# A change to a kernel

A Trainium2 kernel in Tile. Each change is traced through the code before it is run; then its result is given, and at the end why.

## The inputs

From the reference program:

~~~python
D_MODEL = 1024
BATCH = 1
SEQ = 1024
DEPTH = 2
GRID_W = 64
CTX_LEN = 256
N_HEADS_A = 4
DH_A = 64
DV_A = 2 * DH_A
WIDTH_A = N_HEADS_A * DV_A
N_HEADS_B = 4
DK_B = 64
DV_B = 64
WIDTH_BK = N_HEADS_B * DK_B
WIDTH_B = N_HEADS_B * DV_B
FN_GROUPS = 4
FN_GROUP_DIM = 64
WIDTH_C = FN_GROUPS * FN_GROUP_DIM
MIX_WIDTH = WIDTH_A + WIDTH_B + WIDTH_C
PROJ_SIZES = (WIDTH_A, WIDTH_A, WIDTH_A, WIDTH_BK, WIDTH_BK, WIDTH_BK, WIDTH_B, WIDTH_B, WIDTH_C)
PROJ_WIDTH = 3 * WIDTH_A + 3 * WIDTH_BK + 2 * WIDTH_B + WIDTH_C
D_FF = 2816
CONV_W = 3
Q_BLOCK = 128
CHUNK = 64
ROPE_BASE = 10000.0
EPS = 1e-6
kernel_name = 'hybrid_diffattn_hgrn2_fnet_convffn_dit'
_drawn_inputs = setup_inputs
def setup_inputs(seed: int = 0) -> dict:
    key = jax.random.key(seed)
    ks = jax.random.split(key, 20)
    f32 = jnp.float32
    def nrm(k, shape, s):
        return s * jax.random.normal(k, shape, f32)
    return {
        'x': nrm(ks[0], (BATCH, SEQ, D_MODEL), 1.0),
        'c': nrm(ks[1], (BATCH, D_MODEL), 1.0),
        'ctx': nrm(ks[2], (BATCH, CTX_LEN, D_MODEL), 1.0),
        'c_ctx': nrm(ks[3], (D_MODEL,), 1.0),
        'w_ada': nrm(ks[4], (DEPTH, D_MODEL, 6 * D_MODEL), 0.5 * D_MODEL ** -0.5),
        'b_ada': nrm(ks[5], (DEPTH, 6 * D_MODEL), 0.02),
        'norm1_w': 1.0 + nrm(ks[6], (DEPTH, D_MODEL), 0.05),
        'norm2_w': 1.0 + nrm(ks[7], (DEPTH, D_MODEL), 0.05),
        'w_in': nrm(ks[8], (DEPTH, D_MODEL, PROJ_WIDTH), D_MODEL ** -0.5),
        'lam_qk': nrm(ks[9], (DEPTH, 4, DH_A), 0.1),
        'subln_w': 1.0 + nrm(ks[10], (DEPTH, DV_A), 0.05),
        'lb_param': nrm(ks[11], (DEPTH, 2, WIDTH_BK), 0.5),
        'hgrn_norm_w': 1.0 + nrm(ks[12], (DEPTH, DV_B), 0.05),
        'w_fnet': nrm(ks[13], (DEPTH, WIDTH_C, WIDTH_C), WIDTH_C ** -0.5),
        'w_out': nrm(ks[14], (DEPTH, MIX_WIDTH, D_MODEL), MIX_WIDTH ** -0.5),
        'w_up': nrm(ks[15], (DEPTH, D_MODEL, 2 * D_FF), D_MODEL ** -0.5),
        'conv_w': jnp.array([0.0, 1.0, 0.0], f32)[None, :, None] + nrm(ks[16], (DEPTH, CONV_W, 2 * D_FF), 0.2),
        'conv_b': nrm(ks[17], (DEPTH, 2 * D_FF), 0.02),
        'w_down': nrm(ks[18], (DEPTH, D_FF, D_MODEL), D_FF ** -0.5),
        'final_norm_w': 1.0 + nrm(ks[19], (D_MODEL,), 0.05),
    }
def setup_inputs(seed=0):
    import zlib
    import numpy as np
    out = dict(_drawn_inputs(seed))
    spreads = {}
    factors = {'norm1_w': 2.907,
     'lam_qk': 8.0,
     'subln_w': 4.249,
     'hgrn_norm_w': 8.0,
     'conv_b': 6.539,
     'norm2_w': 4.65}
    for name, (base, spread) in spreads.items():
        noise = np.random.default_rng([zlib.crc32(name.encode()), seed]).standard_normal(out[name].shape)
        drawn = base * np.exp(spread * noise) if base else spread * noise
        out[name] = __import__('jax').numpy.asarray(drawn.astype(out[name].dtype))
    for name, factor in factors.items():
        out[name] = (out[name] * factor).astype(out[name].dtype)
    return out
~~~

## The kernel

This version passes the check below. Parts that the changes do not touch are left out, as marked.

~~~python
import math
from contextlib import ExitStack
import concourse.bass as bass
import concourse.tile as tile
from concourse import mybir
from concourse._compat import with_exitstack
F32 = mybir.dt.float32
BF16 = mybir.dt.bfloat16
F32R = mybir.dt.float32r
AF = mybir.ActivationFunctionType
ALU = mybir.AluOpType
AX = mybir.AxisListType
PSUM = bass.MemoryType.PSUM
P = 128
D = 1024
KD = D // P
CTX = 256
LAT = 1024
T = CTX + LAT
DEPTH = 2
NH = 4
DH = 64
CH = 64
NLEV = 7
SG = 256
EB, AHEAD, PC = 2, 1, 1
DFF = 2816
NF = DFF // P
EPS = 1e-6
LAT_CH = [(256, 512), (768, 512)]
CTX_CH = [(0, 256)]
SM = {}
_n = 0
for _l in range(DEPTH):
    for _name, _w in (("b_ada", 48), ("n1", 8), ("n2", 8), ("cw", 132), ("cb", 44), ("sub", 1), ("hg", 1), ("lb", 4)):
        SM[_name, _l] = _n
        _n += _w
SM["fin"] = _n
SM["c"] = _n + 8
NSM = _n + 24
CST = {}
# ... lines 42 to 45 left out
NCST = _n
ROPE_ORDER = [*range(0, 16), *range(32, 48), *range(16, 32), *range(48, 64)]
W_TILES = [*range(8), *range(12, 18), *range(20, 24)]
WT = {n: i for i, n in enumerate(W_TILES)}
def segs(chunks):
    return [(t0 + a, SG) for t0, n in chunks for a in range(0, n, SG)]
def cap(t, off, *dims):
    a = t[:, :] if len(t.shape) == 2 else t
    return bass.AP(a.tensor, a.offset + off, [list(a.ap[0])] + [list(d) for d in dims])
@with_exitstack
def backbone(ctx: ExitStack, tc: tile.TileContext, xt, cvec, wada, wada0, win, winv, wout, wup, wdown, wfn,
             small, lam4, cst, rope, dft, chm, out, dbg=None):
    nc = tc.nc
    V, S, G, PE, DMA = nc.vector, nc.scalar, nc.gpsimd, nc.tensor, nc.sync
    cp = ctx.enter_context(tc.tile_pool(name="const", bufs=1))
    wp = ctx.enter_context(tc.tile_pool(name="w", bufs=3))
    dp = ctx.enter_context(tc.tile_pool(name="dram", bufs=1, space=bass.MemoryType.DRAM))
    cs = cp.tile([P, NCST], F32, name="cs")
    sm = cp.tile([P, NSM], F32, name="sm")
    DMA.dma_start(out=sm, in_=small)
    DMA.dma_start(out=cs, in_=cst)
    def C(name):
        o, w = CST[name]
        return cs[:, o:o + w]
    ident, ones, bdiag = C("id"), C("ones"), C("bd")
    eps_t = cp.tile([P, 1], F32, name="eps_t")
    V.memset(eps_t, EPS)
    one_t = cp.tile([P, 1], F32, name="one_t")
    V.memset(one_t, 1.0)
    vd = [dp.tile([3, T, 256], F32, name=f"vd{l}") for l in range(DEPTH)]
    pj = [dp.tile([NH, 2, P, T], F32, name=f"pj{l}") for l in range(DEPTH)]
    ud = [dp.tile([2, P, T], F32, name=f"ud{l}") for l in range(DEPTH)]
    mgd = [dp.tile([8, P, T], F32, name=f"mgd{l}") for l in range(DEPTH)]
    xsd = dp.tile([KD, P, T], F32, name="xsd")
    csd = dp.tile([2, D], F32, name="csd")
    mod = [[cp.tile([P, 48], F32, name=f"mod{l}_{s}") for s in range(2)] for l in range(DEPTH)]
    scl = [[cp.tile([P, 16], F32, name=f"scl{l}_{s}") for s in range(2)] for l in range(DEPTH)]
    nlam = cp.tile([P, DEPTH], F32, name="nlam")
    subw = cp.tile([P, DEPTH], F32, name="subw")
    lbt = cp.tile([P, 3, 4], F32, name="lbt")
    def mark(label):
        if dbg is not None:
            dbg(label)
    def modcol(l, s, part, k):
        return mod[l][s][:, part * 8 + k: part * 8 + k + 1]
    def load_w(src, n=1024):
        raw = wp.tile([P, 1024], F32, tag="wr", bufs=2, name="wr")
        DMA.dma_start(out=raw[:, :n], in_=src)
        hi = wp.tile([P, 1024], F32R, tag="wh", name="wh")
        S.copy(out=hi[:, :n], in_=raw[:, :n])
        lo = wp.tile([P, 1024], F32R, tag="wl", bufs=2, name="wl")
        G.tensor_tensor(out=lo[:, :n], in0=raw[:, :n], in1=hi[:, :n], op=ALU.subtract)
        return hi, lo
    def terms3(kw):
        first, second = [], []
        for w, c, h in kw:
            first += [(w[0][:, c:c + P], h[0]), (w[0][:, c:c + P], h[1])]
            second.append((w[1][:, c:c + P], h[0]))
        return first + second
    def ada_tiles(pool, l, s, tiles, cb, eng_of, bufs=2):
        for n in tiles:
            raw = pool.tile([P, D], F32, tag="adaw", bufs=bufs, name="adaw")
            DMA.dma_start(out=raw, in_=wada[l, n])
            for si in s:
                acc = mod[l][si][:, n:n + 1]
                junk = pool.tile([P, D], F32, tag="adaj", bufs=1, name="adaj")
                if eng_of() is V:
                    V.scalar_tensor_tensor(out=junk, in0=raw, scalar=1.0, in1=cb[si], op0=ALU.mult, op1=ALU.mult, accum_out=acc)
                else:
                    G.tensor_tensor(out=junk, in0=raw, in1=cb[si], op=ALU.mult)
                    S.activation(out=junk, in_=junk, func=AF.Copy, accum_out=acc)
    def ada_start(pool, psp):
        row = pool.tile([2, D], F32, tag="crow", bufs=1, name="crow")
        DMA.dma_start(out=row, in_=cvec)
        S.activation(out=row, in_=row, func=AF.Silu)
        DMA.dma_start(out=csd, in_=row)
        ct = pool.tile([P, KD, 2], F32, tag="ct", bufs=1, name="ct")
        silu = S.activation(out=ct, in_=sm[:, SM["c"]:SM["c"] + 16].rearrange("p (k s) -> p k s", s=2), func=AF.Silu)
        with tc.issue_after(silu.ins):
            S.preload_act_table_set("natural_log_exp_and_others")
        for i in range(8):
            n0 = (i // 2) * 2 + (i % 2) * 8
            w = pool.tile([P, KD, 256], F32, tag="adaw", bufs=3, name="adaw")
            DMA.dma_start(out=w, in_=wada0[i])
            ps = psp.tile([2, 256], F32, tag="ada", bufs=2, name="adap")
            for k in range(KD):
                PE.matmul(ps, lhsT=ct[:, k, :], rhs=w[:, k, :], start=(k == 0), stop=(k == KD - 1))
            r = pool.tile([2, 256], F32, tag="adar", bufs=2, name="adar")
            S.copy(out=r, in_=ps)
            tp = psp.tile([P, 2, 2], F32, tag="adat", bufs=2, name="adat")
            for j in range(2):
                PE.transpose(tp[:, j, :], r[:, j * P:(j + 1) * P], ident[0:2, 0:2])
            o = SM["b_ada", 0] + n0
            for s in range(2):
                V.tensor_tensor(out=mod[0][s][:, n0:n0 + 2], in0=tp[:, :, s], in1=sm[:, o:o + 2], op=ALU.add)
                if i % 2:
                    mod_scale(0, s, 0, n0 - 8, n0 - 6)
    def ada_quarters(pool, l, s, tiles):
        part = pool.tile([P, len(s), 4, len(tiles)], F32, tag=f"part{len(s)}{len(tiles)}", bufs=1, name="part")
        for q in range(4):
            cb = []
            for si in s:
                t = pool.tile([P, 256], F32, tag=f"cq{si}", bufs=1, name="cq")
                DMA.dma_start(out=t, in_=csd[si, q * 256:(q + 1) * 256].partition_broadcast(P))
                cb.append(t)
            for i, n in enumerate(tiles):
                raw = pool.tile([P, 256], F32, tag="adaq", bufs=2, name="adaq")
                DMA.dma_start(out=raw, in_=wada[l, n, :, q * 256:(q + 1) * 256])
                for si in s:
                    junk = pool.tile([P, 256], BF16, tag="adaj", bufs=1, name="adaj")
                    V.scalar_tensor_tensor(out=junk, in0=raw, scalar=1.0, in1=cb[si], op0=ALU.mult, op1=ALU.mult,
                                           accum_out=part[:, si, q, i:i + 1])
                yield
        n0, n1 = tiles[0], tiles[-1] + 1
        for si in s:
            m = mod[l][si][:, n0:n1]
            V.tensor_tensor(out=m, in0=part[:, si, 0], in1=part[:, si, 1], op=ALU.add)
            for q in (2, 3):
                V.tensor_tensor(out=m, in0=m, in1=part[:, si, q], op=ALU.add)
            mod_bias(l, si, n0, n1)
    def load_c(pool, n):
        cb = []
        for s in range(n):
            t = pool.tile([P, D], F32, tag=f"cb{s}", bufs=1, name="cb")
            DMA.dma_start(out=t, in_=csd[s].partition_broadcast(P))
            cb.append(t)
        return cb
    def mod_bias(l, s, n0, n1):
        o = SM["b_ada", l]
        V.tensor_tensor(out=mod[l][s][:, n0:n1], in0=mod[l][s][:, n0:n1], in1=sm[:, o + n0:o + n1], op=ALU.add)
    def mod_scale(l, s, which, k0=0, k1=KD):
        o = SM["n1" if which == 0 else "n2", l]
        part = 1 if which == 0 else 4
        V.scalar_tensor_tensor(out=scl[l][s][:, which * 8 + k0:which * 8 + k1], in0=mod[l][s][:, part * 8 + k0:part * 8 + k1],
                               scalar=1.0, in1=sm[:, o + k0:o + k1], op0=ALU.add, op1=ALU.mult)
    def ranges(with_ctx):
        return [(256, 1024, 0)] + ([(0, 256, 1)] if with_ctx else [])
    class Rstd:
        def __init__(self, with_ctx, acc, tmp):
            self.lo = 0 if with_ctx else CTX
            self.with_ctx, self.acc, self.tmp, self.n = with_ctx, acc, tmp, 0
        def add(self, x, chunks=None):
            r = slice(self.lo, T)
            if self.n == 0:
                S.activation(out=self.acc[:, r], in_=x[:, r], func=AF.Square)
            else:
                sq = self.tmp()
                S.activation(out=sq[:, r], in_=x[:, r], func=AF.Square)
                V.tensor_tensor(out=self.acc[:, r], in0=self.acc[:, r], in1=sq[:, r], op=ALU.add)
            self.n += 1
        def finish(self, psp, tags=("gl", "gc"), nbuf=(3, 2)):
            acc = self.acc
            pl = psp.tile([P, 1024], F32, tag=tags[0], bufs=nbuf[0], name="ssl")
            for i, (t0, n) in enumerate(LAT_CH):
                PE.matmul(pl[:, i * 512:i * 512 + n], lhsT=ones, rhs=acc[:, t0:t0 + n], start=True, stop=True)
            if self.with_ctx:
                pc = psp.tile([P, 256], F32, tag=tags[1], bufs=nbuf[1], name="ssc")
                PE.matmul(pc, lhsT=ones, rhs=acc[:, 0:256], start=True, stop=True)
            for t0, n, s in ranges(self.with_ctx):
                S.activation(out=acc[:, t0:t0 + n], in_=(pl if s == 0 else pc), func=AF.Ln, scale=1.0 / D, bias=eps_t)
                S.activation(out=acc[:, t0:t0 + n], in_=acc[:, t0:t0 + n], func=AF.Exp, scale=-0.5)
            return acc
    def modulated(xs, rs, l, which, with_ctx, tmp, hp):
        lo = 0 if with_ctx else CTX
        hs = []
        for k in range(KD):
            t = tmp()
            hh = hp.tile([P, T], F32R, tag=f"hh{k}", name="hh")
            hl = hp.tile([P, T], F32R, tag=f"hl{k}", name="hl")
            for t0, n, s in ranges(with_ctx):
                r = slice(t0, t0 + n)
                bias = modcol(l, s, 0 if which == 0 else 3, k)
                V.scalar_tensor_tensor(out=t[:, r], in0=xs[k][:, r], scalar=scl[l][s][:, which * 8 + k:which * 8 + k + 1], in1=rs[:, r],
                                       op0=ALU.mult, op1=ALU.mult)
                if k % 2 == 0:
# ... lines 221 to 224 left out
            if k % 2:
                S.copy(out=hh[:, lo:], in_=t[:, lo:])
                G.tensor_tensor(out=hl[:, lo:], in0=t[:, lo:], in1=hh[:, lo:], op=ALU.subtract)
            hs.append((hh, hl))
        return hs
    def mixers(l, hs, hpool, xsrc, ada):
        last = l == DEPTH - 1
        lo = 256 if last else 0
        both = LAT_CH + CTX_CH
        qch = LAT_CH if last else both
        epool = tc.tile_pool(name=f"stage{l}", bufs=2, side="right")
        ep = epool.__enter__()
        with tc.tile_pool(name=f"psg{l}", bufs=3, space=PSUM) as psg:
            def gemm(nt, chunks, evac):
                w = load_w(win[l, nt])
                for t0, n in chunks:
                    ps = psg.tile([P, 512], F32, tag="g", name="g")
                    for i, (a, b) in enumerate(terms3([(w, k * P, hs[k]) for k in range(KD)])):
                        PE.matmul(ps[:, :n], lhsT=a, rhs=b[:, t0:t0 + n], start=(i == 0), stop=(i == 3 * KD - 1))
                    evac(ps[:, :n], t0, n)
            def gemm_v(j):
                ws = [load_w(winv[l, j, i]) for i in range(2)]
                terms = []
                for i, w in enumerate(ws):
                    for k in range(4):
                        for wi, hi in ((0, 0), (0, 1), (1, 0)):
                            terms.append((wi, hs[i * 4 + k][hi], w[wi][:, k * 256:(k + 1) * 256]))
                terms.sort(key=lambda x: x[0])
                for i in range(T // P):
                    ps = psg.tile([P, 512], F32, tag="g", name="gv")
                    for m, (_, a, b) in enumerate(terms):
                        PE.matmul(ps[:, :256], lhsT=a[:, i * P:(i + 1) * P], rhs=b, start=(m == 0), stop=(m == len(terms) - 1))
                    st = ep.tile([P, 512], F32, tag="st", name="st")
                    S.copy(out=st[:, :256], in_=ps[:, :256])
                    DMA.dma_start(out=vd[l][j, i * P:(i + 1) * P, :], in_=st[:, :256])
            def spill(dst):
                def f(ps, t0, n):
                    st = ep.tile([P, 512], F32, tag="st", name="st")
                    S.copy(out=st[:, :n], in_=ps)
                    DMA.dma_start(out=dst[:, t0:t0 + n], in_=st[:, :n])
                return f
            def head(h):
                gemm(4 + h, both, spill(pj[l][h, 0]))
                gemm(h, qch, spill(pj[l][h, 1]))
            with tc.tile_pool(name=f"psx{l}", bufs=5, space=PSUM) as psx:
                with tc.tile_pool(name=f"hgrn{l}", bufs=1, side="right") as gp:
# ... lines 271 to 282 left out
                zpools = [tc.tile_pool(name=f"za{l}", bufs=1, side="right")]
                zps = [zpools[0].__enter__()]
                rpool = tc.tile_pool(name=f"rope{l}", bufs=2, side="right")
                rpp = rpool.__enter__()
                zls = {}
                def ztiles(i):
                    zl = zps[i].tile([P, 2, T], F32R, tag="zl", name="zl")
                    V.memset(zl[64:128, 0, :].bitcast(F32), 0.0)
                    V.memset(zl[0:64, 1, :].bitcast(F32), 0.0)
                    zls[i] = zl
                rows = (slice(0, 64), slice(64, 128))
                def late(h):
                    zk = zps[h % 2].tile([P, 2, T], F32R, tag="zk", name="zk")
                    zq = zps[h % 2].tile([P, 2, T], F32R, tag="zq", name="zq")
                    zl = zls[h % 2]
                    for isq in range(2):
                        for t0, n in (qch if isq else CTX_CH + LAT_CH):
                            cs_ = slice(t0, t0 + n)
                            raw = rpp.tile([P, 512], F32, tag="raw", bufs=1, name="raw")
                            DMA.dma_start(out=raw[:, :n], in_=pj[l][h, isq, :, cs_])
                            if t0 >= CTX:
                                rp = rpp.tile([P, 2, 512], F32, tag="rp", bufs=1, name="rp")
                                DMA.dma_start(out=rp, in_=rope[:, :, t0 - CTX:t0 - CTX + n])
                                rot = rpp.tile([P, 512], F32, tag="rot", bufs=1, name="rot")
                                for b in range(4):
                                    DMA.dma_start(out=rot[b * 32:b * 32 + 32, :], in_=pj[l][h, isq, (b ^ 1) * 32:(b ^ 1) * 32 + 32, cs_])
                                V.tensor_tensor(out=raw, in0=raw, in1=rp[:, 0, :], op=ALU.mult)
                                G.tensor_tensor(out=rot, in0=rot, in1=rp[:, 1, :], op=ALU.mult)
                                V.tensor_tensor(out=raw, in0=raw, in1=rot, op=ALU.add)
                            hi = rpp.tile([P, 512], F32R, tag="hi", bufs=1, name="hi")
                            lw = rpp.tile([P, 512], F32R, tag="lw", bufs=1, name="lw")
                            scale = DH ** -0.5 if isq else 1.0
                            S.activation(out=hi[:, :n], in_=raw[:, :n], func=AF.Copy, scale=scale)
                            V.scalar_tensor_tensor(out=lw[:, :n], in0=raw[:, :n], scalar=scale, in1=hi[:, :n], op0=ALU.mult, op1=ALU.subtract)
                            for c in range(2):
                                r, ro = rows[c], rows[1 - c]
                                to = [(zq, r, hi), (zq, ro, hi), (zl, r, lw)] if isq else [(zk, r, hi), (zk, ro, lw)]
                                for z, rr, part in to:
                                    DMA.dma_start(out=z[rr, c, cs_].bitcast(F32), in_=part[r, :n].bitcast(F32))
                    return zk, zq, zl
                mark("fnet")
                with tc.tile_pool(name=f"fnet{l}", bufs=1, side="right") as fp:
                    fnet(l, fp, psx, not last)
                    mark("fill2")
                    ztiles(0)
                    zs = [late(0)]
                    head(3)
                    gemm_v(1)
                hpool.__exit__(None, None, None)
        zpools.append(tc.tile_pool(name=f"zb{l}", bufs=1, side="right"))
        zps.append(zpools[1].__enter__())
        ztiles(1)
        MA = (4, 5, 6)
        with tc.tile_pool(name=f"mga{l}", bufs=len(MA), side="left") as mga:
            with tc.tile_pool(name=f"att{l}", bufs=2, side="left") as ap, tc.tile_pool(name=f"psa{l}", bufs=2, space=PSUM) as pst:
                mark("att")
                attention(l, ap, zs, lambda h: zs.append(late(h)), pst)
                mark("mga")
                ms = load_merge(l, MA, mga, last)
            zpools[1].__exit__(None, None, None)
            rpool.__exit__(None, None, None)
            zpools[0].__exit__(None, None, None)
            epool.__exit__(None, None, None)
            xpool = tc.tile_pool(name=f"x{l + 1}", bufs=1, side="right")
            xp = xpool.__enter__()
            xs = [xp.tile([P, T], F32, tag=f"x{k}", name="xs") for k in range(KD)]
            mark("wout")
            MB = (7, 0, 1, 2, 3)
            npool = tc.tile_pool(name=f"ns{l}", bufs=1, side="right")
            np_ = npool.__enter__()
            norm = Rstd(not last, np_.tile([P, T], F32, tag="acc", name="acc"), lambda: np_.tile([P, T], F32, tag="sq", bufs=2, name="sq"))
            with tc.tile_pool(name=f"mgb{l}", bufs=len(MB), side="left") as mgb, tc.tile_pool(name=f"psw{l}", bufs=8, space=PSUM) as psg:
                with tc.tile_pool(name=f"ada{l}", bufs=1, side="left") as pre:
                    mark("ada")
                    ada(pre)
                    mark("wout")
                    ms += load_merge(l, MB, mgb, last)
                    wout_all(l, xs, ms, psg, xsrc, last, norm)
        return xs, xpool, norm, npool
    def load_merge(l, ks, mgp, last):
        ms = []
        for k in ks:
            mh = mgp.tile([P, T], F32R, tag="mh", name="mh")
            ml = mgp.tile([P, T], F32R, tag="ml", name="ml")
            for t0, n in LAT_CH + ([] if last else CTX_CH):
                raw = mgp.tile([P, 512], F32, tag="mraw", bufs=2, name="mraw")
                DMA.dma_start(out=raw[:, :n], in_=mgd[l][k, :, t0:t0 + n])
                S.copy(out=mh[:, t0:t0 + n], in_=raw[:, :n])
                G.tensor_tensor(out=ml[:, t0:t0 + n], in0=raw[:, :n], in1=mh[:, t0:t0 + n], op=ALU.subtract)
            ms.append((k, (mh, ml)))
        return ms
    def wout_all(l, xs, ms, psg, xsrc, last, norm):
        lo = 256 if last else 0
        for d in range(KD):
            DMA.dma_start(out=xs[d][:, lo:], in_=xsrc[d][:, lo:])
            w = load_w(wout[l, d])
            for t0, n in LAT_CH + ([] if last else CTX_CH):
                ps = psg.tile([P, 512], F32, tag="g", name="g")
                for i, (a, b) in enumerate(terms3([(w, k * P, m) for k, m in ms])):
                    PE.matmul(ps[:, :n], lhsT=a, rhs=b[:, t0:t0 + n], start=(i == 0), stop=(i == 3 * KD - 1))
                V.scalar_tensor_tensor(out=xs[d][:, t0:t0 + n], in0=ps[:, :n], scalar=modcol(l, 0 if t0 else 1, 2, d), in1=xs[d][:, t0:t0 + n],
                                       op0=ALU.mult, op1=ALU.add)
            norm.add(xs[d])
    def logsig(gp, ps, n, want_m):
        w = gp.tile([P, 512], F32, tag="w", bufs=2, name="w")
        S.activation(out=w[:, :n], in_=ps, func=AF.Abs)
        S.activation(out=w[:, :n], in_=w[:, :n], func=AF.Exp, scale=-1.0)
        S.activation(out=w[:, :n], in_=w[:, :n], func=AF.Ln, bias=one_t)
        g = gp.tile([P, 512], F32, tag="g", bufs=2, name="g")
        V.scalar_tensor_tensor(out=g[:, :n], in0=ps, scalar=0.0, in1=w[:, :n], op0=ALU.min, op1=ALU.subtract)
        if want_m:
            V.scalar_tensor_tensor(out=w[:, :n], in0=ps, scalar=0.0, in1=w[:, :n], op0=ALU.max, op1=ALU.add)
        return g, w
    def hgrn_pair(l, p, gp, psx, gemm, gemm_v, both, qch):
        last = l == DEPTH - 1
        NCK = T // CH
        kk = gp.tile([P, 2, T], F32, tag="kk", name="kk")
        uw = gp.tile([P, 2, T], F32, tag="uw", name="uw")
        tb = gp.tile([P, 2, NCK], F32, tag="tb", name="tb")
        q = gp.tile([P, T], F32, tag="q", name="q")
        vt = gp.tile([P, T // P, P], F32, tag="vt", name="vt")
        ds = gp.tile([P, 2, NCK, CH], F32, tag="ds", name="ds")
# ... lines 405 to 425 left out
        def qev(ps, t0, n):
            S.copy(out=q[:, t0:t0 + n], in_=ps)
        def gev(ps, t0, n):
            g, _ = logsig(gp, ps, n, False)
            S.activation(out=g[:, :n], in_=g[:, :n], func=AF.Exp)
            V.tensor_tensor(out=g[:, :n], in0=ps, in1=g[:, :n], op=ALU.mult)
            DMA.dma_start(out=mgd[l][4 + p, :, t0:t0 + n], in_=g[:, :n])
# ... lines 433 to 440 left out
        for t0, n in segs(both):
            g0, ng = t0 // P, n // P
            kt = gp.tile([P, 2, SG], F32, tag="A", bufs=2, name="kt")
# ... lines 444 to 450 left out
            for g in range(0, ng, 2):
                tp = psx.tile([P, 2, 2, P], F32, tag="x", name="tp")
# ... lines 453 to 455 left out
                ts = gp.tile([P, 2, 2, P], F32, tag="kts", bufs=2, name="kts")
                S.copy(out=ts, in_=tp)
                kts.append(ts)
            dps = [psx.tile([P, 4, 2, CH], F32, tag="x", name="dps") for _ in range(2)]
# ... lines 460 to 469 left out
        dec = gp.tile([P, 2, NCK], F32, tag="dec", name="dec")
        S.activation(out=dec, in_=tb, func=AF.Exp)
# ... lines 472 to 477 left out
        before = [{orders[d][i]: orders[d][i - 1] for i in range(1, NCK)} for d in range(2)]
        qp = gp.tile([P, 2, 2, SG], F32, tag="qp", name="qp")
        V.memset(qp[0:64, :, 1, :], 0.0)
        V.memset(qp[64:128, :, 0, :], 0.0)
        for t0, n in segs(qch):
            g0, ng, c0, nk = t0 // P, n // P, t0 // CH, n // CH
            e2 = gp.tile([P, 2, SG], F32, tag="A", bufs=2, name="e2")
# ... lines 485 to 495 left out
            for lev in range(NLEV):
                A = gp.tile([P, SG], F32, tag=f"LA{lev}", bufs=1, name="LA")
                if lev < NLEV - 1:
                    m = 1 << lev
                    nb = n // (2 * m)
                    B = gp.tile([P, SG], F32, tag=f"LB{lev}", bufs=1, name="LB")
                    E = gp.tile([P, 2, SG], F32, tag="E", bufs=2, name="E")
# ... lines 503 to 518 left out
            for g in range(ng):
                for h in range(2):
                    sp = psx.tile([P, NLEV, CH], F32, tag="x", name="sp")
# ... lines 522 to 526 left out
                    mk = gp.tile([P, NLEV, CH], F32, tag="mk", bufs=2, name="mk")
                    V.tensor_tensor(out=mk, in0=sp, in1=C("mask").rearrange("p (l t) -> p l t", t=CH), op=ALU.mult)
                    sc = gp.tile([P, CH], F32, tag="sc", bufs=4, name="sc")
                    V.tensor_reduce(out=sc, in_=mk.rearrange("p l t -> p t l"), axis=AX.X, op=ALU.add)
                    scs[g, h] = sc
            o = gp.tile([P, SG], F32, tag="o", bufs=1, name="o")
            for g in range(ng):
                for j in range(2):
                    c = c0 + 2 * g + j
                    ops = psx.tile([P, CH], F32, tag="x", name="ops")
# ... lines 537 to 546 left out
            sq = gp.tile([P, SG], F32, tag="sq", bufs=1, name="sq")
            S.activation(out=sq[:, :n], in_=o[:, :n], func=AF.Square)
            ss = psx.tile([P, 512], F32, tag="x", name="ss")
# ... lines 550 to 553 left out
            gt = gp.tile([P, SG], F32, tag="gt", bufs=1, name="gt")
            DMA.dma_start(out=gt[:, :n], in_=mgd[l][4 + p, :, t0:t0 + n])
            V.scalar_tensor_tensor(out=o[:, :n], in0=o[:, :n], scalar=sm[:, hw:hw + 1], in1=gt[:, :n], op0=ALU.mult, op1=ALU.mult)
            rec = gp.tile([P, SG], F32, tag="rec", bufs=1, name="rec")
            V.tensor_tensor(out=rec[:, :n], in0=o[:, :n], in1=sq[:, :n], op=ALU.mult)
            DMA.dma_start(out=mgd[l][4 + p, :, t0:t0 + n], in_=rec[:, :n])
    def fnet(l, fp, psx, with_ctx):
        wf = fp.tile([P, 2, 256], F32, name="wf")
        DMA.dma_start(out=wf, in_=wfn[l])
        cm = fp.tile([P, 2, 2, P], F32, name="cm")
        DMA.dma_start(out=cm, in_=chm)
        alt = fp.tile([P, 512], F32, name="alt")
        DMA.dma_start(out=alt, in_=dft[2, 0, :, 0, :])
        for t0, L, s in ranges(with_ctx):
            H = L // 2
            nl = H // P
            dm = fp.tile([P, 2, 4, 512], F32, tag="dm", name="dm")
# ... lines 571 to 574 left out
            for i in range(2):
                u = fp.tile([P, 1024], F32, tag="u", name="u")
                DMA.dma_start(out=u[:, :L], in_=ud[l][i, :, t0:t0 + L])
                ue = fp.tile([P, 512], F32, tag="ue", bufs=2, name="ue")
                uo = fp.tile([P, 512], F32, tag="uo", name="uo")
# ... lines 580 to 584 left out
                ve = fp.tile([P, 4, 2, P], F32, tag="ve", name="ve")
                for lt in range(0, nl, 2):
                    n2 = min(2, nl - lt)
                    vp = psx.tile([P, 2, 2, P], F32, tag="x", name="vp")
# ... lines 589 to 593 left out
                u2 = fp.tile([P, 2], F32, tag="u2", bufs=2, name="u2")
                V.tensor_copy(out=u2[:, 0:1], in_=u[:, H:H + 1])
                junk = fp.tile([P, 512], F32, tag="ue", bufs=2, name="junk")
                V.scalar_tensor_tensor(out=junk[:, :H], in0=ue[:, :H], scalar=1.0, in1=alt[:, :H], op0=ALU.mult, op1=ALU.mult,
                                       accum_out=u2[:, 1:2])
                V.tensor_tensor(out=u2[:, 1:2], in0=u2[:, 1:2], in1=u2[:, 0:1], op=ALU.add)
                sp = psx.tile([P, 2], F32, tag="x", name="sp2")
                PE.matmul(sp, lhsT=cm[:, s, 0, :], rhs=u2, start=True, stop=True)
                s2 = fp.tile([P, 2], F32, tag="s2", bufs=2, name="s2")
                V.tensor_copy(out=s2, in_=sp)
                pq = [psx.tile([P, 512], F32, tag="x", name="pq") for _ in range(2)]
# ... lines 605 to 607 left out
                pt = fp.tile([P, 512], F32, tag="ue", bufs=2, name="pt")
                V.scalar_tensor_tensor(out=pt[:, :H], in0=alt[:, :H], scalar=s2[:, 0:1], in1=pq[0][:, :H], op0=ALU.mult, op1=ALU.add)
                y = fp.tile([P, 1024], F32, tag="y", bufs=2, name="y")
# ... lines 611 to 614 left out
            for nt in range(2):
                for c0 in range(0, L, 512):
                    n = min(512, L)
                    fps = psx.tile([P, 512], F32, tag="x", name="fps")
                    for i in range(2):
                        PE.matmul(fps[:, :n], lhsT=wf[:, i, nt * P:(nt + 1) * P], rhs=ys[i][:, c0:c0 + n], start=(i == 0), stop=(i == 1))
                    fo = fp.tile([P, 512], F32, tag="ue", bufs=2, name="fo")
                    S.copy(out=fo[:, :n], in_=fps[:, :n])
                    DMA.dma_start(out=mgd[l][6 + nt, :, t0 + c0:t0 + c0 + n], in_=fo[:, :n])
    def attention(l, ap, zs, more, pst):
        last = l == DEPTH - 1
        q0 = 256 if last else 0
        def prep(h):
            if len(zs) == h:
                more(h)
            zk, zq, zl = zs[h]
            vt = ap.tile([P, T // P, P], F32, tag="vt", name="vt")
            DMA.dma_start(out=vt, in_=vd[l][h // 2, :, h % 2 * P:(h % 2 + 1) * P].rearrange("(g p) v -> p g v", p=P))
            oh = ap.tile([P, 10, P], F32, tag="oh", name="oh")
            st = ap.tile([P, 4, 10], F32, tag="st", name="st")
            heads[h] = {"zk": zk, "zq": zq, "zl": zl, "vt": vt, "oh": oh, "st": st}
        def post(h):
# ... lines 637 to 643 left out
            for b0 in range(a, b, 4):
                nb = min(4, b - b0)
                tp = pst.tile([P, 512], F32, tag="t", name="tp")
                for j in range(nb):
                    PE.transpose(tp[:, j * P:(j + 1) * P], oh[:, b0 + j, :], ident)
                mo = ap.tile([P, 512], F32, tag="mo", name="mo")
                S.activation(out=mo[:, :nb * P], in_=tp[:, :nb * P], func=AF.Copy, scale=subw[:, l:l + 1])
                DMA.dma_start(out=mgd[l][h, :, b0 * P:(b0 + nb) * P], in_=mo[:, :nb * P])
        def scores(h, qt):
# ... lines 653 to 657 left out
            mx = ap.tile([P, 6], F32, tag="mx", bufs=4, name="mx")
            for c in range(2):
                sp = pst.tile([P, 1536], F32, tag="s", name="sp")
# ... lines 661 to 666 left out
                e = ap.tile([P, T], F32, tag=f"e{c}", bufs=EB, name="e")
                S.activation(out=e[:, :nk], in_=sv, func=AF.Exp, bias=mx[:, c:c + 1], accum_out=st[:, c, qt:qt + 1])
                es_.append(e)
            return nk, mx, es_
        def values(h, qt, nk, mx, es_):
# ... lines 672 to 675 left out
            if qt % 3 == PC:
                G.tensor_scalar(out=es_[1][:, :nk], in0=es_[1][:, :nk], scalar1=mx[:, 2:3], scalar2=None, op0=ALU.mult)
                G.tensor_tensor(out=es_[0][:, :nk], in0=es_[0][:, :nk], in1=es_[1][:, :nk], op=ALU.add)
            else:
                V.scalar_tensor_tensor(out=es_[0][:, :nk], in0=es_[1][:, :nk], scalar=mx[:, 2:3], in1=es_[0][:, :nk], op0=ALU.mult, op1=ALU.add)
            at = ap.tile([P, 10, P], F32, tag="at", name="at")
            for b in range(0, nk // P, 4):
                nb = min(4, nk // P - b)
                tp = pst.tile([P, 512], F32, tag="t", name="tp")
# ... lines 685 to 687 left out
            op = pst.tile([P, P], F32, tag="t", name="op")
# ... lines 689 to 691 left out
            jk = ap.tile([P, P], F32, tag="jk", name="jk")
            S.activation(out=jk, in_=op, func=AF.Square, accum_out=st[:, 2, qt:qt + 1])
        heads = {}
        qts = list(range(q0 // P, 10))
# ... lines 696 to 698 left out
        def finish():
            h, qt, a = pend.pop(0)
            values(h, qt, *a)
            if qt == qts[-1]:
                post(h)
# ... lines 704 to 713 left out
    def gemm_t(psp, terms, with_ctx, evac):
        pl = psp.tile([P, 1024], F32, tag="gl", bufs=3, name="gl")
        nt = len(terms)
        for i, (t0, n) in enumerate(LAT_CH):
            for j, (a, b) in enumerate(terms):
                PE.matmul(pl[:, i * 512:i * 512 + n], lhsT=a, rhs=b[:, t0:t0 + n], start=(j == 0), stop=(j == nt - 1))
        pc = None
        if with_ctx:
            pc = psp.tile([P, 256], F32, tag="gc", bufs=2, name="gc")
            for j, (a, b) in enumerate(terms):
                PE.matmul(pc, lhsT=a, rhs=b[:, 0:256], start=(j == 0), stop=(j == nt - 1))
        evac(pl, 256, 1024, 0)
        if with_ctx:
            evac(pc, 0, 256, 1)
    def phase_c(l, xs, hs, psp, fp, norm, rest, PART=2):
        last = l == DEPTH - 1
        lo = 256 if last else 0
        if True:
            cw, cb = SM["cw", l], SM["cb", l]
            def conv(nt):
                w = load_w(wup[l, nt])
                terms = terms3([(w, k * P, hs[k]) for k in range(KD)])
                cv = fp.tile([P, T], F32, tag="cv", bufs=3, name="cv")
                def tap(j):
                    return sm[:, cw + nt * 3 + j:cw + nt * 3 + j + 1]
                def ev(ps, t0, n, s):
                    S.activation(out=cv[:, t0:t0 + n], in_=ps, func=AF.Identity, scale=tap(1), bias=sm[:, cb + nt:cb + nt + 1])
                    V.scalar_tensor_tensor(out=cv[:, t0 + 1:t0 + n], in0=ps[:, 0:n - 1], scalar=tap(0), in1=cv[:, t0 + 1:t0 + n], op0=ALU.mult, op1=ALU.add)
                    V.scalar_tensor_tensor(out=cv[:, t0:t0 + n - 1], in0=ps[:, 1:n], scalar=tap(2), in1=cv[:, t0:t0 + n - 1], op0=ALU.mult, op1=ALU.add)
                gemm_t(psp, terms, not last, ev)
                return cv
            def up(f):
                g = conv(f)
                silu = S.activation(out=g[:, lo:], in_=g[:, lo:], func=AF.Silu)
                if f == NF - 1:
                    with tc.issue_after(silu.ins):
                        S.preload_act_table_set("natural_log_exp_and_others")
                v = conv(NF + f)
                V.tensor_tensor(out=v[:, lo:], in0=g[:, lo:], in1=v[:, lo:], op=ALU.mult)
                ah = fp.tile([P, T], F32R, tag="ah", bufs=PART + 1, name="ah")
                al = fp.tile([P, T], F32R, tag="al", bufs=PART + 1, name="al")
                S.copy(out=ah[:, lo:], in_=v[:, lo:])
                V.tensor_tensor(out=al[:, lo:], in0=v[:, lo:], in1=ah[:, lo:], op=ALU.subtract)
                return ah, al
            def down(fs, end=False):
                ws = [(load_w(wdown[l, f]), a) for f, a in fs]
                for d in range(KD):
                    terms = terms3([(w, d * P, act) for w, act in ws])
                    def ev(ps, t0, n, s, d=d):
                        V.scalar_tensor_tensor(out=xs[d][:, t0:t0 + n], in0=ps, scalar=modcol(l, s, 5, d), in1=xs[d][:, t0:t0 + n],
                                               op0=ALU.mult, op1=ALU.add)
                    gemm_t(psp, terms, not last, ev)
                    if end:
                        norm.add(xs[d])
            todo = []
            for f in range(NF):
                todo.append((f, up(f)))
                for _ in range(32 if f < 1 else 10):
                    next(rest, None)
                if len(todo) == PART + 1:
                    down(todo[:PART])
                    todo = todo[PART:]
            down(todo, True)
    turn = [0]
    def eng():
        turn[0] += 1
        return G if turn[0] % 3 == 1 else V
    xpool = tc.tile_pool(name="x0", bufs=1, side="right")
    xp = xpool.__enter__()
    xs = [xp.tile([P, T], F32, tag=f"x{k}", name="xs") for k in range(KD)]
    prepool = tc.tile_pool(name="pre0", bufs=1, side="right")
    pre = prepool.__enter__()
    pspool = tc.tile_pool(name="ps0", bufs=1, space=PSUM)
    ps0 = pspool.__enter__()
    n1 = tc.tile_pool(name="n1", bufs=1, side="right")
    np_ = n1.__enter__()
    hpool = tc.tile_pool(name="h0", bufs=1, side="left")
    hp = hpool.__enter__()
    mark("norm1_0")
    def ntmp():
        return np_.tile([P, T], F32, tag="t", bufs=2, name="t")
    norm = Rstd(True, np_.tile([P, T], F32, tag="acc", name="acc"), ntmp)
    for k in range(KD):
        DMA.dma_start(out=xs[k], in_=xt[k])
        norm.add(xs[k])
    rs = norm.finish(ps0, nbuf=(1, 1))
    mark("ada_first")
    ada_start(pre, ps0)
    mark("mod1_0")
    hs = modulated(xs, rs, 0, 0, True, ntmp, hp)
    if True:
        lq = pre.tile([P, DEPTH, 4, DH], F32, tag="lq", name="lq")
        DMA.dma_start(out=lq, in_=lam4)
        lt = pre.tile([P, DEPTH, 2, DH], F32, tag="lt", name="lt")
        V.tensor_tensor(out=lt, in0=lq[:, :, 0:4:2, :], in1=lq[:, :, 1:4:2, :], op=ALU.mult)
        ls = pre.tile([P, DEPTH, 2], F32, tag="ls", name="ls")
        V.tensor_reduce(out=ls, in_=lt, axis=AX.X, op=ALU.add)
        S.activation(out=ls, in_=ls, func=AF.Exp)
        for l in range(DEPTH):
            li = 0.8 - 0.6 * math.exp(-0.3 * l)
            V.tensor_tensor(out=nlam[:, l:l + 1], in0=ls[:, l, 1:2], in1=ls[:, l, 0:1], op=ALU.subtract)
            V.tensor_scalar(out=nlam[:, l:l + 1], in0=nlam[:, l:l + 1], scalar1=-li, scalar2=None, op0=ALU.add)
            V.tensor_scalar(out=subw[:, l:l + 1], in0=sm[:, SM["sub", l]:SM["sub", l] + 1], scalar1=1.0 - li, scalar2=None, op0=ALU.mult)
        x0, x1 = (sm[:, SM["lb", i]:SM["lb", i] + 4] for i in range(2))
        lw = pre.tile([P, 3, 4], F32, tag="lw", name="lw")
        V.tensor_tensor(out=lw[:, 0, :], in0=x0, in1=x1, op=ALU.max)
        V.tensor_tensor(out=lw[:, 1, :], in0=x0, in1=lw[:, 0, :], op=ALU.subtract)
        V.tensor_tensor(out=lw[:, 2, :], in0=x1, in1=lw[:, 0, :], op=ALU.subtract)
        lx = pre.tile([P, 3, 4], F32, tag="lx", name="lx")
        S.activation(out=lx[:, 1:3, :], in_=lw[:, 1:3, :], func=AF.Exp)
        V.tensor_tensor(out=lx[:, 0, :], in0=lx[:, 1, :], in1=lx[:, 2, :], op=ALU.add)
        S.activation(out=lx[:, 0, :], in_=lx[:, 0, :], func=AF.Ln)
        V.tensor_tensor(out=lbt[:, 0, :], in0=lw[:, 2, :], in1=lx[:, 0, :], op=ALU.subtract)
        V.tensor_tensor(out=lbt[:, 1, :], in0=lw[:, 1, :], in1=lx[:, 0, :], op=ALU.subtract)
        V.tensor_tensor(out=lbt[:, 2, :], in0=x0, in1=x1, op=ALU.subtract)
    for p_ in (n1, pspool, prepool, xpool):
        p_.__exit__(None, None, None)
    def ada0(pre):
        cb = load_c(pre, 2)
        for n0, n1 in ((16, 24), (24, 40)):
            ada_tiles(pre, 0, (0, 1), range(n0, n1), cb, eng)
            for s in range(2):
                mod_bias(0, s, n0, n1)
        for s in range(2):
            mod_scale(0, s, 1)
    def ada_rest(pool):
        yield from ada_quarters(pool, 0, (0, 1), range(40, 48))
        yield from ada_quarters(pool, 1, (0, 1), range(0, 16))
        for s in range(2):
            mod_scale(1, s, 0)
        yield from ada_quarters(pool, 1, (0,), range(16, 48))
        mod_scale(1, 0, 1)
    for l in range(DEPTH):
        last = l == DEPTH - 1
        src = [xt[k] for k in range(KD)] if l == 0 else [xsd[k] for k in range(KD)]
        xs, xpool, norm, npool = mixers(l, hs, hpool, src, ada0 if l == 0 else lambda pre: None)
        pspool = tc.tile_pool(name=f"psbc{l}", bufs=1, space=PSUM)
        psp = pspool.__enter__()
        h2pool = tc.tile_pool(name=f"h2{l}", bufs=1, side="left")
        hp = h2pool.__enter__()
        mark(f"norm2_{l}")
        with tc.tile_pool(name=f"n2{l}", bufs=2, side="right") as n2:
            rs = norm.finish(psp)
            hs = modulated(xs, rs, l, 1, not last, lambda: n2.tile([P, T], F32, tag="t", name="t"), hp)
        npool.__exit__(None, None, None)
        mark(f"ffn_{l}")
        fpool = tc.tile_pool(name=f"ffn{l}", bufs=2, side="right")
        fp = fpool.__enter__()
        def ftmp():
            return fp.tile([P, T], F32, tag="cv", bufs=3, name="t")
        norm = Rstd(not last, fp.tile([P, T], F32R, tag="ah", bufs=3, name="acc").bitcast(F32), ftmp)
        rpool = tc.tile_pool(name=f"rest{l}", bufs=1, side="right")
        phase_c(l, xs, hs, psp, fp, norm, iter(()) if last else ada_rest(rpool.__enter__()))
        if not last:
            rpool.__exit__(None, None, None)
        rs = norm.finish(psp)
        h2pool.__exit__(None, None, None)
        if not last:
            mark("norm1_1")
            for k in range(KD):
                DMA.dma_start(out=xsd[k][:, CTX:], in_=xs[k][:, CTX:])
            hpool = tc.tile_pool(name=f"h{l + 1}", bufs=1, side="left")
            hs = modulated(xs, rs, l + 1, 0, True, ftmp, hpool.__enter__())
        else:
            mark("final")
            for k in range(KD):
                o = ftmp()
                V.scalar_tensor_tensor(out=o[:, CTX:], in0=xs[k][:, CTX:], scalar=sm[:, SM["fin"] + k:SM["fin"] + k + 1], in1=rs[:, CTX:],
                                       op0=ALU.mult, op1=ALU.mult)
                DMA.dma_start(out=out[k], in_=o[:, CTX:])
        for p_ in (fpool, pspool, xpool):
            p_.__exit__(None, None, None)
def _constants(np):
    f32 = np.float32
    cst = np.zeros((P, NCST), f32)
    def put(name, a):
        o, w = CST[name]
        cst[:, o:o + w] = a
# ... lines 892 to 898 left out
    for lev in range(NLEV - 1):
        m = 1 << lev
        mk[:, lev] = (s[:, None] // (2 * m) == t[None] // (2 * m)) & (s[:, None] // m != t[None] // m)
    mk[:, NLEV - 1] = s[:, None] == t[None]
    put("mask", mk.reshape(P, -1))
    put("rst", (np.arange(512) % CH != 0)[None])
    half = DH // 2
    inv = (10000.0 ** (-np.arange(0, half, 2, dtype=np.float64) / half)).astype(f32)
    pos_r = np.repeat(np.arange(LAT // 64), 64).astype(f32)
    pos_c = np.tile(np.arange(64), LAT // 64).astype(f32)
    ar, ac = pos_r[:, None] * inv, pos_c[:, None] * inv
    ang = np.concatenate([ar, ar, ac, ac], axis=-1).astype(np.float64)
    sgn = np.where(np.arange(DH) % 32 < 16, -1.0, 1.0)
# ... lines 912 to 915 left out
    for si, L in enumerate((LAT, CTX)):
        H = L // 2
        ij = (np.arange(H)[:, None] * np.arange(H)[None]) % L
        for a, f in enumerate((np.cos, np.sin)):
            m = f(2 * np.pi * ij / L)
            dft[a, si, :, :H // P, :H] = m.reshape(H // P, P, H).transpose(1, 0, 2)
    dft[2, 0, :, 0:2, :] = np.where(np.arange(1024) % 2 == 0, 1.0, -1.0).reshape(1, 2, 512)
    ij = (np.arange(64)[:, None] * np.arange(64)[None]) % 64
    chm = np.zeros((P, 2, 2, P), f32)
    for si, L in enumerate((LAT, CTX)):
        for a, f in enumerate((np.cos, np.sin)):
            chm[:, si, a] = np.kron(np.eye(2), f(2 * np.pi * ij / 64)) / math.sqrt(64 * L)
    return cst, rope, dft, chm
def _layout(np, i):
    A = np.ascontiguousarray
    i = {k: np.asarray(v) for k, v in i.items()}
    def wt(w):
        l, k, n = w.shape
        return A(w.reshape(l, k // P, P, n // P, P).transpose(0, 3, 2, 1, 4)).reshape(l, n // P, P, k)
    def cols(v):
        return v.reshape(-1, P).T
    xt = np.concatenate([i["ctx"][0], i["x"][0]], axis=0).T.reshape(KD, P, T)
    small = np.zeros((P, NSM), np.float32)
    for l in range(DEPTH):
        def put(name, a):
            small[:, SM[name, l]:SM[name, l] + a.shape[1]] = a
        put("b_ada", cols(i["b_ada"][l]))
        put("n1", cols(i["norm1_w"][l]))
        put("n2", cols(i["norm2_w"][l]))
        put("cw", i["conv_w"][l].reshape(3, 44, P).transpose(2, 1, 0).reshape(P, 132))
        put("cb", cols(i["conv_b"][l]))
        put("sub", i["subln_w"][l].reshape(P, 1))
        put("hg", np.concatenate([i["hgrn_norm_w"][l]] * 2).reshape(P, 1))
# ... lines 949 to 952 left out
    qk = np.arange(i["w_in"].shape[2])
    qk[:1024] = (np.arange(16)[:, None] * DH + np.array(ROPE_ORDER)[None]).reshape(-1)
    return {
        "xt": A(xt),
# ... lines 957 to 966 left out
        "small": small,
        "lam4": A(np.broadcast_to(i["lam_qk"][None], (P, DEPTH, 4, DH))),
        "cst": cst, "rope": rope, "dft": dft, "chm": chm,
    }
def kernel(**inputs):
    import numpy as _np
    import concourse.bacc as _bacc
    import concourse.tile as _tile
    from concourse import mybir as _mybir
    from concourse.bass_utils import run_bass_kernel_spmd as _run
    nc = _bacc.Bacc("TRN2", target_bir_lowering=False, num_devices=1)
    arrays = _layout(_np, inputs)
    args = {k: nc.dram_tensor(k, a.shape, _mybir.dt.from_np(a.dtype), kind="ExternalInput").ap() for k, a in arrays.items()}
    args["out"] = nc.dram_tensor("out", (KD, P, LAT), _mybir.dt.float32, kind="ExternalOutput").ap()
    with _tile.TileContext(nc, schedule_with_timeline_sim=True) as tc:
        backbone(tc, **args)
    r = _run(nc, [arrays], core_ids=[0])
# ... lines 984 to 986 left out
~~~

## The check

Each version is built for the chip and then run in the instruction-level simulator with its race detector on. The run must end, and the outputs must be finite and agree with the reference within bounds. A version can fail by a data race, a semaphore race, a deadlock, NaN or inf, wrong values, a read of memory that it has not written, or a refusal by the build. The simulator fills memory that was never written with NaN and refuses most reads of bytes that still belong to an earlier tile. Tile gives a tile its slot at its first write; tiles of one tag take their slots in the order in which the code first writes them, while other ready work may be reordered; a deadlock over slots is found when the kernel is built. The race detector takes semaphore waits and drains, with what follows from them, as order. Queue order serves between TensorE's matmuls and transposes, except in the row-tile case below; on another engine it does not order a compute instruction's write after an earlier compute instruction's read, whatever the distance. It also counts as data races, when nothing orders them, two engines on one PSUM bank and 32-partition quadrant, reads included; two matmuls from different row tiles of one tiling mode into one bank and quadrant; and two Pool instructions in which different Q7 cores both read or both write the same 16 partitions, the cores being counted from each operand's start partition. A wait on an engine's compute instruction covers its earlier compute instructions. Most reads of SBUF or PSUM bytes last written under another tensor's name are refused, padding included.

## Change 1, to the kernel above

~~~diff
--- before.py
+++ after.py
@@ -117,11 +117,11 @@
     def ada_start(pool, psp):
         row = pool.tile([2, D], F32, tag="crow", bufs=1, name="crow")
         DMA.dma_start(out=row, in_=cvec)
-        S.activation(out=row, in_=row, func=AF.Silu)
+        silu0 = S.activation(out=row, in_=row, func=AF.Silu)
         DMA.dma_start(out=csd, in_=row)
         ct = pool.tile([P, KD, 2], F32, tag="ct", bufs=1, name="ct")
         silu = S.activation(out=ct, in_=sm[:, SM["c"]:SM["c"] + 16].rearrange("p (k s) -> p k s", s=2), func=AF.Silu)
-        with tc.issue_after(silu.ins):
+        with tc.issue_after(silu0.ins), tc.issue_after(silu.ins):
             S.preload_act_table_set("natural_log_exp_and_others")
         for i in range(8):
             n0 = (i // 2) * 2 + (i % 2) * 8
@@ -151,11 +151,12 @@
             for i, n in enumerate(tiles):
                 raw = pool.tile([P, 256], F32, tag="adaq", bufs=2, name="adaq")
                 DMA.dma_start(out=raw, in_=wada[l, n, :, q * 256:(q + 1) * 256])
+                after = yield
                 for si in s:
                     junk = pool.tile([P, 256], BF16, tag="adaj", bufs=1, name="adaj")
-                    V.scalar_tensor_tensor(out=junk, in0=raw, scalar=1.0, in1=cb[si], op0=ALU.mult, op1=ALU.mult,
-                                           accum_out=part[:, si, q, i:i + 1])
-                yield
+                    with tc.issue_after(after):
+                        V.scalar_tensor_tensor(out=junk, in0=raw, scalar=1.0, in1=cb[si], op0=ALU.mult, op1=ALU.mult,
+                                               accum_out=part[:, si, q, i:i + 1])
         n0, n1 = tiles[0], tiles[-1] + 1
         for si in s:
             m = mod[l][si][:, n0:n1]
@@ -730,17 +731,26 @@
         lo = 256 if last else 0
         if True:
             cw, cb = SM["cw", l], SM["cb", l]
+            next(rest, None)
+            def fill(after, n):
+                for _ in range(n):
+                    try:
+                        rest.send(after.ins)
+                    except StopIteration:
+                        pass
             def conv(nt):
                 w = load_w(wup[l, nt])
                 terms = terms3([(w, k * P, hs[k]) for k in range(KD)])
                 cv = fp.tile([P, T], F32, tag="cv", bufs=3, name="cv")
+                last_ = [None]
                 def tap(j):
                     return sm[:, cw + nt * 3 + j:cw + nt * 3 + j + 1]
                 def ev(ps, t0, n, s):
                     S.activation(out=cv[:, t0:t0 + n], in_=ps, func=AF.Identity, scale=tap(1), bias=sm[:, cb + nt:cb + nt + 1])
                     V.scalar_tensor_tensor(out=cv[:, t0 + 1:t0 + n], in0=ps[:, 0:n - 1], scalar=tap(0), in1=cv[:, t0 + 1:t0 + n], op0=ALU.mult, op1=ALU.add)
-                    V.scalar_tensor_tensor(out=cv[:, t0:t0 + n - 1], in0=ps[:, 1:n], scalar=tap(2), in1=cv[:, t0:t0 + n - 1], op0=ALU.mult, op1=ALU.add)
+                    last_[0] = V.scalar_tensor_tensor(out=cv[:, t0:t0 + n - 1], in0=ps[:, 1:n], scalar=tap(2), in1=cv[:, t0:t0 + n - 1], op0=ALU.mult, op1=ALU.add)
                 gemm_t(psp, terms, not last, ev)
+                fill(last_[0], 2)
                 return cv
             def up(f):
                 g = conv(f)
@@ -760,16 +770,16 @@
                 for d in range(KD):
                     terms = terms3([(w, d * P, act) for w, act in ws])
                     def ev(ps, t0, n, s, d=d):
-                        V.scalar_tensor_tensor(out=xs[d][:, t0:t0 + n], in0=ps, scalar=modcol(l, s, 5, d), in1=xs[d][:, t0:t0 + n],
-                                               op0=ALU.mult, op1=ALU.add)
+                        last_[0] = V.scalar_tensor_tensor(out=xs[d][:, t0:t0 + n], in0=ps, scalar=modcol(l, s, 5, d), in1=xs[d][:, t0:t0 + n],
+                                                          op0=ALU.mult, op1=ALU.add)
+                    last_ = [None]
                     gemm_t(psp, terms, not last, ev)
+                    fill(last_[0], 1)
                     if end:
                         norm.add(xs[d])
             todo = []
             for f in range(NF):
                 todo.append((f, up(f)))
-                for _ in range(32 if f < 1 else 10):
-                    next(rest, None)
                 if len(todo) == PART + 1:
                     down(todo[:PART])
                     todo = todo[PART:]
@@ -830,14 +840,13 @@
         p_.__exit__(None, None, None)
     def ada0(pre):
         cb = load_c(pre, 2)
-        for n0, n1 in ((16, 24), (24, 40)):
+        for n0, n1 in ((16, 24), (24, 40), (40, 48)):
             ada_tiles(pre, 0, (0, 1), range(n0, n1), cb, eng)
             for s in range(2):
                 mod_bias(0, s, n0, n1)
         for s in range(2):
             mod_scale(0, s, 1)
     def ada_rest(pool):
-        yield from ada_quarters(pool, 0, (0, 1), range(40, 48))
         yield from ada_quarters(pool, 1, (0, 1), range(0, 16))
         for s in range(2):
             mod_scale(1, s, 0)
@@ -863,7 +872,7 @@
             return fp.tile([P, T], F32, tag="cv", bufs=3, name="t")
         norm = Rstd(not last, fp.tile([P, T], F32R, tag="ah", bufs=3, name="acc").bitcast(F32), ftmp)
         rpool = tc.tile_pool(name=f"rest{l}", bufs=1, side="right")
-        phase_c(l, xs, hs, psp, fp, norm, iter(()) if last else ada_rest(rpool.__enter__()))
+        phase_c(l, xs, hs, psp, fp, norm, (x for x in ()) if last else ada_rest(rpool.__enter__()))
         if not last:
             rpool.__exit__(None, None, None)
         rs = norm.finish(psp)
~~~

### Trace

1. The diff, hunk by hunk.
 - `ada_start`: `silu0` names the first Silu, and the table preload is now traced inside two `tc.issue_after` blocks. No memory changes.
 - `ada_quarters`: the bare `yield` becomes `after = yield`, placed between the DMA into `raw` (tag `adaq`, bufs=2) and the Vector reduction into `part`. The reduction is wrapped in `tc.issue_after(after)`.
 - `phase_c`, `conv`: adds `next(rest, None)`, `fill`, `last_`, and `fill(last_[0], 2)` after each up-GEMM.
 - `down`: `last_`, and `fill(last_[0], 1)` for each d.
 - Main loop of `phase_c`: the `range(32 if f < 1 else 10)` stepping is removed.
 - `ada0`: gains the group (40, 48). `ada_rest` loses the matching `ada_quarters` call.
 - Call site: `iter(())` becomes `(x for x in ())`.

2. `ada_start`. The preload is a ScalarE instruction, and both `silu0` and `silu` are earlier ScalarE instructions, so both edges point backwards in trace order. `silu0` only waits on the `cvec` DMA and `silu` on the `sm` DMA, and neither depends on the preload. No cycle arises. The Ln and Exp uses later still find their table, because the Trainium skill says the back end places a load before every activation that needs one.

3. Generator protocol. Can `rest.send(after.ins)` reach a generator that has not started? `next(rest, None)` runs first and stops at the first `after = yield`, after one `raw` DMA. A later `send` resumes with a real instruction. `yield from` passes `send` through to the inner generator; when the inner one ends, the outer code runs on and starts the next inner one with a plain next, which stops at its own first yield. For the last layer `(x for x in ())` is a generator, so it has `send`; the initial `next` exhausts it, and `send` then raises `StopIteration`, which `fill` catches. This place closes.

4. What `after` is. In `conv`, `last_[0]` is the last `V.scalar_tensor_tensor` of `ev`. In `down`, `last_ = [None]` is set after `ev` is defined but before `gemm_t` calls it, so the closure finds it. Both values are VectorE instructions, and so are the held reductions. Each edge goes to an instruction already traced, which does not need the reduction: `ev` reads `ps`, `cv`, `xs`, `sm` or `mod[0]`. The part-5 columns of `mod[0]` now come from `ada0`. No loop is seen here.

5. Slots. With the yield after the DMA, one `raw` is loaded and waiting while the next send traces its reduction and then the next DMA. That is two live `adaq` slots at most, against bufs=2. `cq` has bufs=1: the DMA of quarter q+1 comes after the last reduction of quarter q in the code, so its release is already traced. `part` is a distinct tag for 2 streams × 16 tiles and for 1 × 32. Dropping the 2 × 8 `part` only lowers the space used.

6. `ada0` with (40, 48). `ada_tiles` writes `mod[0][s][:, n:n+1]` for n = 40..47 through `accum_out`, and `mod_bias(0, s, 40, 48)` adds the bias. The first reader is `modcol(0, s, 5, d)`, columns 40 + d, in `down` of layer 0, which is later. `mod_scale(0, s, 1)` reads part 4, columns 32..39, written by group (24, 40). Layer 0 is covered, and the tags `adaw` and `adaj` keep their shapes.

7. How many resumptions does the remaining work need? `ada_rest` now yields 4 quarters × 16 tiles = 64 times in the first call and 4 × 32 = 128 in the second, so 192 in all. The initial `next` reaches yield 1. Send k performs the reduction for yield k and runs to yield k+1. To run the second call's closing sums, its `mod_bias(1, 0, 16, 48)` and then `mod_scale(1, 0, 1)`, send 192 is needed.

8. How many sends are made? `NF = 2816 // 128 = 22`. Each `up` calls `conv` twice, each with `fill(…, 2)`: 22 × 2 × 2 = 88. `down` with PART=2: f=0 and f=1 leave two in `todo`; f=2 makes three and runs `down` on 0 and 1, leaving one; f=4 runs again, and so on to f=20. That is 10 calls. After f=21 `todo` holds 20 and 21, and `down(todo, True)` is the eleventh. Each has `fill(…, 1)` for 8 values of d: 11 × 8 = 88. The total is 88 + 88 = 176.
 As a cross-check, the earlier code had 32 + 128 + 64 = 224 yields against 32 + 21 × 10 = 242 calls, so its generator did finish.

9. Is the rest run somewhere else? 176 is 16 short of 192. After send 64 the first call is complete, so `mod[1][s][:, 0:16]` and `scl[1][s][:, 0:8]` exist; that happens well before `modulated(xs, rs, l + 1, 0, …)`. Of the second call, sends 65..176 do 112 reductions: quarters 0, 1 and 2 in full (96) and tiles 0..15 of quarter 3. The generator is left suspended at tile 16 of quarter 3. Nothing in the printed code drains it: after `phase_c` comes only `rpool.__exit__`. Closing the generator runs no arithmetic, since no `finally` stands there. For layer 1, `mixers` receives `lambda pre: None`, so `ada` writes nothing either.

10. What is missing. `m = mod[l][si][:, n0:n1]` for l=1, si=0, columns 16..47, is written only in the tail that never runs: the first add of `part`, the two further adds and `mod_bias`. `scl[1][0][:, 8:16]` is written only by `mod_scale(1, 0, 1)`, also never reached. Both tiles do have slots, from columns 0:16 and 0:8.

11. First reader. In layer 1, `wout_all` uses `scalar=modcol(l, 0 if t0 else 1, 2, d)` with t0 = 256 and 768, which is `mod[1][0]` column 16 + d. That column was never written by any instruction. The `const` pool holds these tiles for the whole kernel, so no other tile's values stand there: the bytes are the NaN fill. Later `modulated(…, l=1, which=1)` would read `scl[1][0][:, 8:16]` and columns 24..31 too, and the last `down` columns 40..47.

12. Weighing. The generator, closure, slot and engine suspicions closed. The count is fixed by Python at trace time, so every schedule omits the same instructions. The forecast is a read of never-written modulation columns in layer 1's output projection; NaN reaching `xs` would be its consequence and the second way to name it. No earlier race or cycle was found.

Verdict before the run: it reads memory that it has not written, or goes out of bounds (chance of passing: 3 in 100).

### Result

The version read memory that it had not written, or went out of bounds.

~~~text
RuntimeError: Attempt to read data for sbuf tensor mod1_0_83 (id: 12) accessed memory that's uninitialized
~~~

## Trying a fix

Steps 9 to 11 found this fault: the message's `mod1_0_83` is `mod[1][0]`, left without columns 16..47 by the 16 missing sends. The repair must supply at least 192 sends, each with a real instruction; `conv` has one at hand.

~~~diff
--- before.py
+++ after.py
@@ -751,5 +751,5 @@
                     last_[0] = V.scalar_tensor_tensor(out=cv[:, t0:t0 + n - 1], in0=ps[:, 1:n], scalar=tap(2), in1=cv[:, t0:t0 + n - 1], op0=ALU.mult, op1=ALU.add)
                 gemm_t(psp, terms, not last, ev)
-                fill(last_[0], 2)
+                fill(last_[0], 3)
                 return cv
             def up(f):
~~~

Three sends in each of 44 `conv` calls and 88 in `down` make 220 against 192. Send 192 falls in the second `conv` of f=19, so the sums, `mod_bias` and `mod_scale(1, 0, 1)` are traced before layer 1; later sends meet the caught `StopIteration`. No tile grows and every edge still points backwards. The risk left is a slot wait from the denser filling, or a race in layer 1 that the stopped run hid. Chance of passing: 91 in 100.

The patched version passed the check.

The run confirms that 220 sends reach the closing code and that the denser filling causes no deadlock over slots and no race in this check; the patched version was not run on a chip. The patch cures the fault: the missing reductions, sums, bias and scale are issued. It replaces the change's pace of two sends per `conv` by three, and keeps the edges and early yields. Another place to mend is `fill(last_[0], 1)` in `down`. No hunk was tested alone.

## Why change 1 failed

The rule that decides the case comes from the code: a Python generator that is never resumed past a `yield` traces nothing that stands after it, so those instructions are absent from every schedule. Before the change the old loop protected these lines, with 242 calls for 224 yields. A chip would be harmed too (not run): those modulation values are never computed there either.

The trace in hindsight. Steps 7 to 9 decided it, and they hold: 192 sends needed, 176 made. The recount agrees, including the ten `down` calls at f = 2, 4 to 20 plus the final one.

The message confirms the tile of step 11. It does not name the reading instruction, so `wout_all` as the first reader stays likely only. The patched version keeps the same `issue_after` edges, early yields and buffer counts, so its pass bears out steps 2 to 5 for the build and the simulator. No second fault showed.

To carry over. When work in a Python generator is stepped from other places, recount the resumptions its closing code needs against the resumptions made, including the one that runs the code after the last yield, and look for a drain.
